# A change to a kernel

A Trainium2 kernel in Tile. Each change is traced through the code before it is run; then its result is given, and at the end why.

## The inputs

From the reference program:

~~~python
D_MODEL = 2048
BATCH = 1
SEQ = 256
DEPTH = 1
GRID_W = 64
HEAD_DIM = 128
NA_HEADS = 4
NA_WIN_R = 8
NA_WIN_C = 16
DA_HEADS = 4
DA_QK_DIM = 64
DA_V_DIM = 2 * DA_QK_DIM
DA_BLOCK = 128
GDN_HEADS = 8
GDN_DK = 128
GDN_DV = 128
GDN_CONV = 5
GDN_CHUNK = 64
N_BRANCHES = 3
FFN_HIDDEN = (((8 * D_MODEL + 2) // 3 + 255) // 256) * 256
RMS_EPS = 1e-6
NA_W = NA_HEADS * HEAD_DIM
DA_QK_W = DA_HEADS * 2 * DA_QK_DIM
DA_V_W = DA_HEADS * DA_V_DIM
GDN_K_W = GDN_HEADS * GDN_DK
GDN_V_W = GDN_HEADS * GDN_DV
GDN_CONV_CH = 2 * GDN_K_W + GDN_V_W
IN_SIZES = (NA_W, NA_W, NA_W, DA_QK_W, DA_QK_W, DA_V_W, GDN_K_W, GDN_K_W, GDN_V_W, GDN_V_W, 2 * GDN_HEADS, 2 * GDN_HEADS)
IN_WIDTH = sum(IN_SIZES)
kernel_name = "hybrid_natten_diffattn_gdn_block"
_drawn_inputs = setup_inputs
def setup_inputs(seed: int = 0) -> dict:
    key = jax.random.key(seed)
    ks = jax.random.split(key, 32)
    f32 = jnp.float32
    L, D = DEPTH, D_MODEL
    def nrm(k, shape, scale):
        return jax.random.normal(k, shape, f32) * scale
    dt = jnp.exp(jax.random.uniform(ks[18], (L, 2, GDN_HEADS), f32, math.log(1e-3), math.log(1e-1)))
    return {
        "x": nrm(ks[0], (BATCH, SEQ, D), 1.0),
        "c": nrm(ks[1], (BATCH, D), 1.0),
        "ada_w": nrm(ks[2], (L, D, 6 * D), 0.5 * D ** -0.5),
        "ada_b": nrm(ks[3], (L, 6 * D), 0.02),
        "norm1_g": 1.0 + nrm(ks[4], (L, D), 0.02),
        "norm2_g": 1.0 + nrm(ks[5], (L, D), 0.02),
        "w_in": nrm(ks[6], (L, D, IN_WIDTH), D ** -0.5),
        "gate_w": nrm(ks[7], (L, D, N_BRANCHES * D), D ** -0.5),
        "gate_b": nrm(ks[8], (L, N_BRANCHES * D), 0.1),
        "na_qnorm_g": 1.0 + nrm(ks[9], (L, HEAD_DIM), 0.02),
        "na_knorm_g": 1.0 + nrm(ks[10], (L, HEAD_DIM), 0.02),
        "na_rpb": nrm(ks[11], (L, NA_HEADS, 2 * NA_WIN_R - 1, 2 * NA_WIN_C - 1), 0.1),
        "da_qnorm_g": 1.0 + nrm(ks[12], (L, DA_QK_DIM), 0.02),
        "da_knorm_g": 1.0 + nrm(ks[13], (L, DA_QK_DIM), 0.02),
        "da_lambda": nrm(ks[14], (L, 4, DA_QK_DIM), 0.1),
        "da_subln_g": 1.0 + nrm(ks[15], (L, DA_V_DIM), 0.02),
        "gdn_conv_w": nrm(ks[16], (L, GDN_CONV, GDN_CONV_CH), GDN_CONV ** -0.5),
        "gdn_a_log": jnp.log(jax.random.uniform(ks[17], (L, 2, GDN_HEADS), f32, 1.0, 16.0)),
        "gdn_dt_bias": dt + jnp.log(-jnp.expm1(-dt)),
        "gdn_norm_g": 1.0 + nrm(ks[19], (L, GDN_DV), 0.02),
        "w_branch_a": nrm(ks[20], (L, NA_W, D), NA_W ** -0.5),
        "w_branch_b": nrm(ks[21], (L, DA_V_W, D), DA_V_W ** -0.5),
        "w_branch_c": nrm(ks[22], (L, GDN_V_W, D), GDN_V_W ** -0.5),
        "w_out": nrm(ks[23], (L, D, D), D ** -0.5),
        "ffn_w1": nrm(ks[24], (L, D, FFN_HIDDEN), D ** -0.5),
        "ffn_w3": nrm(ks[25], (L, D, FFN_HIDDEN), D ** -0.5),
        "ffn_w2": nrm(ks[26], (L, FFN_HIDDEN, D), FFN_HIDDEN ** -0.5),
    }
def setup_inputs(seed=0):
    import zlib
    import numpy as np
    out = dict(_drawn_inputs(seed))
    spreads = {}
    factors = {'norm1_g': 8.0,
     'norm2_g': 8.0,
     'gate_b': 8.0,
     'na_qnorm_g': 8.0,
     'na_knorm_g': 8.0,
     'na_rpb': 8.0,
     'da_qnorm_g': 8.0,
     'da_knorm_g': 8.0,
     'da_lambda': 5.346,
     'da_subln_g': 8.0,
     'gdn_norm_g': 8.0}
    for name, (base, spread) in spreads.items():
        noise = np.random.default_rng([zlib.crc32(name.encode()), seed]).standard_normal(out[name].shape)
        drawn = base * np.exp(spread * noise) if base else spread * noise
        out[name] = jnp.asarray(drawn.astype(out[name].dtype))
    for name, factor in factors.items():
        out[name] = (out[name] * factor).astype(out[name].dtype)
    return out
~~~

## The kernel

This version passes the check below. Parts that the changes do not touch are left out, as marked.

~~~python
import numpy as np
import concourse.bass as bass
from concourse import mybir
F32 = mybir.dt.float32
F32R = mybir.dt.float32r
AF = mybir.ActivationFunctionType
ALU = mybir.AluOpType
AX = mybir.AxisListType
PSUM = bass.MemoryType.PSUM
P = 128
T = 256
D = 2048
KT = 16
EPS = 1e-6
LAM_INIT = 0.2
SLICES = [2, 3, 4, 7]
SET_LNEXP = "natural_log_exp_and_others"
SET_SILU = "silu_and_others"
SET_SIGM = "sigmoid_and_others"
WIN_ORDER = ["c%d" % i for i in range(24)] + ["ba"] + ["z%d" % i for i in range(8)] \
    + ["n%d" % i for i in range(12)] + ["d%d" % i for i in range(12)]
V_ADAB, V_G1, V_G2, V_GB, V_CW, V_C = 0, 96, 112, 128, 176, 296
V_NAQ, V_NAK, V_DAQ, V_DAK, V_SUB, V_GN, V_ALOG, V_DTB = range(312, 320)
V_N = 320
C_ID, C_ONE, C_MEAN, C_BLK, C_TRIF, C_TRIB, C_XOR, C_RAMP = 0, 128, 256, 384, 512, 640, 768, 768 + 7 * 128
C_N = C_RAMP + 384
def slice_tiles():
    k0, res = 0, []
    for n in SLICES:
        res.append(list(range(k0, k0 + n)))
        k0 += n
    return res
def stream_plan():
    groups = []
    for s, ks in enumerate(slice_tiles()):
        for n in range(len(WIN_ORDER)):
            groups.append((("in", s, n), [("win", k, n) for k in ks]))
    for n in range(16):
# ... lines 39 to 56 left out
def ada_plan():
    res = []
    for ks in slice_tiles():
        cols = [k for k in ks] + [16 + k for k in ks]
        res.append((cols, max(1, 16 // len(cols))))
    for sec in (2, 3, 4, 5):
        for j in range(4):
            res.append(([16 * sec + 4 * j + i for i in range(4)], 4))
    return res
def hybrid_kernel(tc, xT, wst, ada, vec, cst, nab, lamv, out):
    nc = tc.nc
    from contextlib import ExitStack
    es = ExitStack()
    pool = lambda name, bufs, **k: es.enter_context(tc.tile_pool(name=name, bufs=bufs, **k))
    one = pool("one", 1)
    rawp = pool("raw", 3)
    whl = pool("whl", 3)
    pgp = pool("pg", 35)
    hpp = pool("hp", 3)
    ps = pool("ps", 4, space=PSUM)
    uid = [0]
    def nm(s):
        uid[0] += 1
        return "%s_%d" % (s, uid[0])
    def page(name, dt=F32):
        return pgp.tile([P, 1024], dt, tag="pg", name=nm(name))
    def half(name, dt=F32):
        return hpp.tile([P, 512], dt, tag="hp", name=nm(name))
    def psd():
        return ps.tile([P, 512], F32, tag="sd", name=nm("sd"))
    def pmm():
        return ps.tile([P, 512], F32, tag="mm", name=nm("mm"))
    def small(name, w):
        return one.tile([P, w], F32, name=nm(name))
    mm, act, V = nc.tensor.matmul, nc.scalar.activation, nc.vector
    tt, stt, ts = V.tensor_tensor, V.scalar_tensor_tensor, V.tensor_scalar
    nosync = mybir.DependencyInfo(mybir.DependencyClass.NoSync, mybir.DependencyReason.DATA)
    phase = {"gate": None, "ins": []}
    def special(i):
        if phase["gate"] is not None:
            tc.add_manual_dep(i.ins, phase["gate"].ins.name, nosync, reason="table phase")
        phase["ins"].append(i)
        return i
    def new_phase(name):
        g = nc.scalar.preload_act_table_set(name)
        for i in phase["ins"]:
            tc.add_manual_dep(g.ins, i.ins.name, nosync, reason="table phase")
        if phase["gate"] is not None:
            tc.add_manual_dep(g.ins, phase["gate"].ins.name, nosync, reason="table phase")
        phase["gate"], phase["ins"] = g, []
    def sact(*a, **k):
        return special(act(*a, **k))
    vt = small("vec", V_N)
    nc.scalar.dma_start(vt, vec)
    ct = small("cst", C_N)
    nc.scalar.dma_start(ct, cst)
    lamt = small("lam", 256)
    nc.scalar.dma_start(lamt, lamv)
    IDN, ONE, MEAN = ct[:, C_ID:C_ID + P], ct[:, C_ONE:C_ONE + P], ct[:, C_MEAN:C_MEAN + P]
    BLK, TRIF, TRIB = ct[:, C_BLK:C_BLK + P], ct[:, C_TRIF:C_TRIF + P], ct[:, C_TRIB:C_TRIB + P]
    eps = small("eps", 1)
    V.memset(eps, EPS)
    def col(i):
        return vt[:, i:i + 1]
    xpg = []
    for j in range(4):
        t = page("x")
        nc.sync.dma_start(t, xT[j])
        xpg.append(t)
    def tile_of(pages, k):
        return pages[k // 4][:, (k % 4) * T:(k % 4 + 1) * T]
    sc = small("sc", 16)
# ... lines 129 to 132 left out
    for cols, r in aplan:
        aoff.append(aoff[-1] + len(cols) * P * D)
    acc = {}
    def ada_units(gi):
        cols, r = aplan[gi]
        n = len(cols)
        nt = -(-16 // r)
        hf = -(-n // 2) if n * P > 1024 else n
        def unit(u):
            k0 = u * r
            rr = min(r, 16 - k0)
            raw = rawp.tile([P, 2048], F32, tag="raw", name=nm("araw"))
            o = aoff[gi] + k0 * P * n * P
            src = ada[o:o + P * rr * n * P].rearrange("(p f) -> p f", p=P)
            nc.sync.dma_start(raw[:, :rr * n * P], src)
            if u == 0:
                acc[gi] = [page("acc") for _ in range(-(-n // hf))]
            for kk in range(rr):
                k = k0 + kk
                for a, c0 in zip(acc[gi], range(0, n, hf)):
                    w = (min(n, c0 + hf) - c0) * P
                    src = raw[:, (kk * n + c0) * P:(kk * n + c0) * P + w]
                    if k == 0:
                        ts(a[:, :w], src, sc[:, 0:1], None, op0=ALU.mult)
                    else:
                        stt(a[:, :w], src, sc[:, k:k + 1], a[:, :w], op0=ALU.mult, op1=ALU.add)
            if u == nt - 1:
                pt = psd()
                for i in range(n):
                    a = acc[gi][i // hf]
                    mm(pt[:, i:i + 1], a[:, (i % hf) * P:(i % hf + 1) * P], ONE[:, 0:1], start=True, stop=True)
                i = 0
                while i < n:
                    j = i
                    while j + 1 < n and cols[j + 1] == cols[j] + 1:
                        j += 1
                    c = cols[i]
                    w = j - i + 1
                    tt(mod[:, c:c + w], pt[:, i:j + 1], vt[:, V_ADAB + c:V_ADAB + c + w], op=ALU.add)
                    i = j + 1
                del acc[gi]
        return [lambda u=u: unit(u) for u in range(nt)]
    for u in ada_units(0):
        u()
    new_phase(SET_LNEXP)
    rstd = small("rstd", T)
    def finish_rms(pt, dst):
        v = half("v")
        ts(v[:, :T], pt[:, :T], 1.0 / 16, EPS, op0=ALU.mult, op1=ALU.add)
        sact(dst, pt[:, :T], AF.Ln, bias=eps, scale=1.0 / 16)
        sact(dst, dst, AF.Exp, scale=-0.5)
        tt(v[:, T:], dst, dst, op=ALU.mult)
        stt(v[:, T:], v[:, T:], -0.5, v[:, :T], op0=ALU.mult, op1=ALU.mult)
        stt(dst, v[:, T:], 1.5, dst, op0=ALU.add, op1=ALU.mult)
    pt = psd()
    for j in range(4):
        sq = page("sq")
        act(sq, xpg[j], AF.Square)
        for i in range(4):
            mm(pt[:, :T], MEAN, sq[:, i * T:(i + 1) * T], start=(j + i == 0), stop=(j == 3 and i == 3))
    finish_rms(pt, rstd)
    G = small("G", 32)
    def make_h(hh, hl, pages, ks, r, sh, scl, g, goff):
        k0, w = ks[0], len(ks)
        stt(G[:, goff + k0:goff + k0 + w], mod[:, scl + k0:scl + k0 + w], 1.0,
            vt[:, g + k0:g + k0 + w], op0=ALU.add, op1=ALU.mult)
        for k in ks:
            t = half("ht")
            s = mod[:, sh + k:sh + k + 1]
            stt(t[:, :T], tile_of(pages, k), G[:, goff + k:goff + k + 1], r, op0=ALU.mult, op1=ALU.mult)
            hi = tile_of(hh, k)
            act(hi, t[:, :T], AF.Identity, bias=s)
            stt(tile_of(hl, k), t[:, :T], s, hi.bitcast(F32), op0=ALU.add, op1=ALU.subtract)
    def split(hi, lo, src):
        nc.scalar.copy(hi, src)
        tt(lo, src, hi.bitcast(F32), op=ALU.subtract)
    hh = [page("hh", F32R) for _ in range(4)]
    hl = [page("hl", F32R) for _ in range(4)]
    make_h(hh, hl, xpg, slice_tiles()[0], rstd, 0, 16, V_G1, 0)
    U = {}
    def upage(key):
        if key not in U:
            U[key] = page("u" + key)
        return U[key]
    def u_of(n):
        name = WIN_ORDER[n]
        if name == "ba":
            if "ba" not in U:
                U["ba"] = half("ba")
            return U["ba"][:, :T]
        i = int(name[1:])
        return upage(name[0] + str(i // 4))[:, (i % 4) * T:(i % 4 + 1) * T]
    ydict = {}
    def rms_page(u, lhs, g, mul=None, scale=1.0):
        sq = page("sq")
        act(sq, u, AF.Square)
        r = page("r")
        yield
        for j in range(2):
            pt = psd()
            mm(pt, lhs, sq[:, j * 512:(j + 1) * 512], start=True, stop=True)
            sact(r[:, j * 512:(j + 1) * 512], pt, AF.Ln, bias=eps)
        yield
        for j in range(2):
            s = slice(j * 512, (j + 1) * 512)
            sact(r[:, s], r[:, s], AF.Exp, scale=-0.5)
            stt(u[:, s], u[:, s], g, r[:, s], op0=ALU.mult, op1=ALU.mult)
            yield
    def to_tokens(u, dst, n=4):
        for j in range(2):
            pt = psd()
            for i in range(4):
                b = j * 4 + i
                nc.tensor.transpose(pt[:, i * P:(i + 1) * P], u[:, b * P:(b + 1) * P], IDN)
            nc.scalar.copy(dst[:, j * 512:(j + 1) * 512], pt)
            yield
    def transpose_p(p):
        pt = psd()
        for kt in range(2):
            for qt in range(2):
                nc.tensor.transpose(pt[:, kt * T + qt * P:kt * T + (qt + 1) * P],
                                    p[:, qt * T + kt * P:qt * T + (kt + 1) * P], IDN)
        r = half("pT")
        nc.scalar.copy(r, pt)
        return r
    def na_side():
        bias = [page("nab") for _ in range(2)]
        for j in range(2):
            nc.gpsimd.dma_start(bias[j], nab[j])
        q, k, v = U["n0"], U["n1"], U["n2"]
        yield from rms_page(q, MEAN, col(V_NAQ))
        yield from rms_page(k, MEAN, col(V_NAK))
        vt_ = page("vtok")
        yield from to_tokens(v, vt_)
        yh, yl = page("yah", F32R), page("yal", F32R)
        ydict["a"] = (yh, yl)
        st = small("nast", 32)
        for h in range(4):
            pt = psd()
            for qt in range(2):
                mm(pt[:, qt * T:(qt + 1) * T], q[:, h * T + qt * P:h * T + (qt + 1) * P],
                   k[:, h * T:(h + 1) * T], start=True, stop=True)
            s = half("s")
            stt(s, pt, float(P) ** -0.5, bias[h // 2][:, (h % 2) * 512:(h % 2 + 1) * 512], op0=ALU.mult, op1=ALU.add)
            yield
            m, z = st[:, h * 8:h * 8 + 2], st[:, h * 8 + 2:h * 8 + 4]
            V.tensor_reduce(m, s[:].rearrange("p (a b) -> p a b", a=2), AX.X, ALU.max, negate=True)
            for qt in range(2):
                w = slice(qt * T, (qt + 1) * T)
                sact(s[:, w], s[:, w], AF.Exp, bias=m[:, qt:qt + 1], accum_out=z[:, qt:qt + 1])
            yield
            V.reciprocal(z, z)
            for qt in range(2):
                w = slice(qt * T, (qt + 1) * T)
                ts(s[:, w], s[:, w], z[:, qt:qt + 1], None, op0=ALU.mult)
            pT = transpose_p(s)
            yield
            po = psd()
            for kt in range(2):
                mm(po[:, :T], vt_[:, (h * 2 + kt) * P:(h * 2 + kt + 1) * P], pT[:, kt * T:(kt + 1) * T],
                   start=(kt == 0), stop=(kt == 1))
            split(yh[:, h * T:(h + 1) * T], yl[:, h * T:(h + 1) * T], po[:, :T])
            yield
    def lam_side():
        lt = small("lt", 132)
        for j in range(2):
            tt(lt[:, j * 64:(j + 1) * 64], lamt[:, j * 128:j * 128 + 64], lamt[:, j * 128 + 64:j * 128 + 128], op=ALU.mult)
        V.tensor_reduce(lt[:, 128:130], lt[:, 0:128].rearrange("p (a b) -> p a b", a=2), AX.X, ALU.add)
        sact(lt[:, 128:130], lt[:, 128:130], AF.Exp)
        stt(lt[:, 130:131], lt[:, 128:129], LAM_INIT, lt[:, 129:130], op0=ALU.add, op1=ALU.subtract)
        ts(lt[:, 131:132], col(V_SUB), 1.0 - LAM_INIT, None, op0=ALU.mult)
        ydict["lam"] = lt[:, 130:131]
        ydict["sub"] = lt[:, 131:132]
    def da_side():
        q, k, v = U["d0"], U["d1"], U["d2"]
        lam_side()
        g8 = small("g8", 1)
        ts(g8, col(V_DAQ), 0.125, None, op0=ALU.mult)
        yield from rms_page(q, BLK, g8)
        yield from rms_page(k, BLK, col(V_DAK))
        vt_ = page("vtok")
        yield from to_tokens(v, vt_)
        yh, yl = page("ybh", F32R), page("ybl", F32R)
        ydict["b"] = (yh, yl)
        st = small("dast", 64)
        o = page("o")
        c0 = ct[:]
        ramp = bass.AP(c0.tensor, c0.offset + C_RAMP, [list(c0.ap[0]), [P, 2], [1, T]])
        for h in range(4):
            a = half("a")
            maps, zs = [], []
            for m in range(2):
                pt = psd()
                for qt in range(2):
                    mm(pt[:, (1 - qt) * T:(2 - qt) * T], q[m * 64:(m + 1) * 64, h * T + qt * P:h * T + (qt + 1) * P],
                       k[m * 64:(m + 1) * 64, h * T:(h + 1) * T], start=True, stop=True)
                s = half("s")
                s3, p3 = s[:].rearrange("p (a b) -> p a b", a=2), pt[:].rearrange("p (a b) -> p a b", a=2)
                stt(s3, ramp, -(2.0 ** (-2 * (h + 1))), p3, op0=ALU.mult, op1=ALU.add)
                yield
                b0 = h * 16 + m * 8
                mx, z = st[:, b0:b0 + 2], st[:, b0 + 2:b0 + 4]
                V.tensor_reduce(mx, s3, AX.X, ALU.max, negate=True)
                for j in range(2):
                    w = slice(j * T, (j + 1) * T)
                    sact(s[:, w], s[:, w], AF.Exp, bias=mx[:, j:j + 1], accum_out=z[:, j:j + 1])
                yield
                V.reciprocal(z, z)
                maps.append(s)
                zs.append(z)
            tt(zs[1], zs[1], ydict["lam"].broadcast_to([P, 2]), op=ALU.mult)
            for j in range(2):
                w = slice(j * T, (j + 1) * T)
                ts(maps[1][:, w], maps[1][:, w], zs[1][:, j:j + 1], None, op0=ALU.mult)
                stt(a[:, (1 - j) * T:(2 - j) * T], maps[0][:, w], zs[0][:, j:j + 1], maps[1][:, w],
                    op0=ALU.mult, op1=ALU.subtract)
            yield
            pT = transpose_p(a)
            yield
            po = psd()
            for kt in range(2):
                mm(po[:, :T], vt_[:, (h * 2 + kt) * P:(h * 2 + kt + 1) * P], pT[:, kt * T:(kt + 1) * T],
                   start=(kt == 0), stop=(kt == 1))
            nc.scalar.copy(o[:, h * T:(h + 1) * T], po[:, :T])
            yield
        yield from rms_page(o, MEAN, ydict["sub"])
        for j in range(2):
            s = slice(j * 512, (j + 1) * 512)
            split(yh[:, s], yl[:, s], o[:, s])
            yield
    def conv_side(page_i):
        u = U["c%d" % page_i]
        for i in range(4):
            t = page_i * 4 + i
            src = u[:, i * T:(i + 1) * T]
            a = half("cv")
            ts(a[:, :T], src, col(V_CW + t * 5 + 2), None, op0=ALU.mult)
            for tap in (0, 1, 3, 4):
                d = tap - 2
                lo, hi = max(0, -d), T - max(0, d)
                stt(a[:, lo:hi], src[:, lo + d:hi + d], col(V_CW + t * 5 + tap), a[:, lo:hi], op0=ALU.mult, op1=ALU.add)
            sact(src, a[:, :T], AF.Silu)
            yield
    def z_side():
        for j in range(2):
            u = U["z%d" % j]
            for s in (slice(0, 512), slice(512, 1024)):
                sact(u[:, s], u[:, s], AF.Silu)
            yield
    gd = {}
    def bcast(colap, n):
        return colap.unsqueeze(2).broadcast_to([P, n, P])
    def three(t, n=4):
        return t.rearrange("p (h n) -> p h n", h=n)
    def gdn_small():
        ba = U["ba"]
        x = half("gx")
        gb = half("gb")
        V.memset(gb[:, :T], 0.0)
        b, al, w = ba[0:16, :T], ba[32:48, :T], x[0:16, :T]
        sact(w, b, AF.Exp, scale=-1.0)
        ts(w, w, 1.0, None, op0=ALU.add)
        V.reciprocal(gb[0:16, :T], w)
        xa, xb = x[32:48, :T], x[32:48, T:]
        ts(al, al, vt[32:48, V_DTB:V_DTB + 1], None, op0=ALU.add)
        act(xa, al, AF.Abs)
        sact(xa, xa, AF.Exp, scale=-1.0)
        sact(xa, xa, AF.Ln, bias=1.0)
        stt(xb, al, 0.0, xa, op0=ALU.max, op1=ALU.add)
        ea = small("ea", 1)
        sact(ea[32:48, :], vt[32:48, V_ALOG:V_ALOG + 1], AF.Exp)
        ts(gb[32:48, :T], xb, ea[32:48, :], -1.0, op0=ALU.mult, op1=ALU.mult)
        yield
        gt = small("gt", 96)
        pt = psd()
        for c in range(2):
            nc.tensor.transpose(pt[:, c * P:(c + 1) * P], gb[:, c * P:(c + 1) * P], IDN)
        V.tensor_copy(gt[:].rearrange("p (c n) -> p c n", c=2), pt[:, :T].rearrange("p (c n) -> p c n", c=2)[:, :, 0:48])
        yield
        pt = psd()
        for c in range(2):
            g0 = c * 48 + 32
            mm(pt[:, c * 32:c * 32 + 8], TRIF, gt[:, g0:g0 + 8], start=True, stop=True)
            mm(pt[:, c * 32 + 8:c * 32 + 16], TRIB, gt[:, g0 + 8:g0 + 16], start=True, stop=True)
            mm(pt[:, c * 32 + 16:c * 32 + 32], ONE, gt[:, g0:g0 + 16], start=True, stop=True)
        gc = small("gc", 64)
        V.tensor_copy(gc, pt[:, :64])
        g3 = gc[:].rearrange("p (c n) -> p c n", c=2)
        beg, ekt = small("beg", 32), small("ekt", 32)
        b3, e3 = beg[:].rearrange("p (c n) -> p c n", c=2), ekt[:].rearrange("p (c n) -> p c n", c=2)
        sact(b3, g3[:, :, 0:16], AF.Exp)
        tt(b3, b3, gt[:].rearrange("p (c n) -> p c n", c=2)[:, :, 0:16], op=ALU.mult)
        tt(e3, g3[:, :, 16:32], g3[:, :, 0:16], op=ALU.subtract)
        sact(ekt, ekt, AF.Exp)
        gd.update(gt=gt, gc=gc, beg=beg, ekt=ekt)
        yield
    def gdn_norms(hg):
        yield from rms_page(U["c%d" % hg], ONE, float(P) ** -0.5)
        yield from rms_page(U["c%d" % (2 + hg)], ONE, 1.0)
    def gdn_decay(hg, c):
        gt, gc = gd["gt"], gd["gc"]
# ... lines 434 to 452 left out
        tt(d2, d1, tb, op=ALU.min)
        tt(d1, d1, tb, op=ALU.max)
        sact(d2, d2, AF.Exp)
        sact(d1, d1, AF.Exp, scale=-1.0)
# ... lines 457 to 459 left out
    def gdn_prep(hg, c):
        gt = gd["gt"]
# ... lines 462 to 472 left out
        def blk(t, i):
            return t[:, i * T + c * P:i * T + (c + 1) * P]
# ... lines 475 to 480 left out
        A = d1
        tt(A, d1, pk, op=ALU.mult)
        tt(A, A, bm, op=ALU.mult)
        gd[("A", hg, c)] = A
        kq = page("kq")
        tt(d2, d2, pq, op=ALU.mult)
# ... lines 487 to 489 left out
        yield
    def sel(t, b, i=None):
        a = t[:]
        n, off = (256 // b, a.offset) if i is None else (64 // b, a.offset + i * P)
        return bass.AP(a.tensor, off, [list(a.ap[0]), [2 * b, n], [512 + b, 2], [1, b]])
    def nat(t, b):
        return t.rearrange("p (n f b) -> p n f b", f=2, b=b)
    def gdn_inverse(hg, c):
        A = gd.pop(("A", hg, c))
        X, Y = page("X"), page("Y")
        ib = IDN.unsqueeze(1).broadcast_to([P, 8, P])
        nc.gpsimd.tensor_copy(three(X[:], 8), ib)
        nc.gpsimd.tensor_copy(three(Y[:], 8), ib)
        yield
        for l in range(7):
            b = 1 << l
            msk = ct[:, C_XOR + l * P:C_XOR + (l + 1) * P].unsqueeze(1).broadcast_to([P, 4, P])
            q = half("q")
            if l == 0:
                nc.gpsimd.tensor_tensor(three(q[:]), three(A), msk, op=ALU.mult)
                r = psd()
                for i in range(4):
                    nc.tensor.transpose(r[:, i * P:(i + 1) * P], q[:, i * P:(i + 1) * P], IDN)
                nc.gpsimd.tensor_tensor(sel(X, b), sel(X, b), nat(q[:], b), op=ALU.subtract)
                tt(sel(Y, b), sel(Y, b), nat(r[:], b), op=ALU.subtract)
# ... lines 515 to 536 left out
        gt = gd["gt"]
# ... lines 538 to 540 left out
        def blk(t, i):
            return t[:, i * T + c * P:i * T + (c + 1) * P]
# ... lines 543 to 559 left out
        Y, vb, kk = gd.pop(("Y", hg, c)), gd.pop(("vb", hg, c)), gd.pop(("kk", hg, c))
# ... lines 561 to 569 left out
        pt = psd()
# ... lines 571 to 574 left out
        pt = psd()
# ... lines 576 to 608 left out
    def gdn_final(hg):
        o = gd.pop(("o", hg))
        yield from rms_page(o, MEAN, col(V_GN))
        yh, yl = page("ych", F32R), page("ycl", F32R)
        z = U["z%d" % hg]
        for s in (slice(0, 512), slice(512, 1024)):
            tt(o[:, s], o[:, s], z[:, s], op=ALU.mult)
            split(yh[:, s], yl[:, s], o[:, s])
            yield
        ydict["c%d" % hg] = (yh, yl)
    def both(a, b):
        while a or b:
            if a and next(a, "end") == "end":
                a = None
            yield
            if b and next(b, "end") == "end":
                b = None
            yield
    def gdn_early():
        for hg in range(2):
            yield from gdn_norms(hg)
        for hg in range(2):
            for c in range(2):
                yield from gdn_decay(hg, c)
# ... lines 633 to 645 left out
    side = []
    def run_side(n):
        while n > 0 and side:
            if next(side[0], "end") == "end":
                side.pop(0)
            else:
                n -= 1
    def flush():
        while side:
            run_side(1 << 30)
    plan = stream_plan()
    tiles = []
    for gi, (key, tl) in enumerate(plan):
# ... lines 659 to 662 left out
    def load(ch):
        if ch in raws or ch >= nhalf // 2:
            return
        t = rawp.tile([P, 2048], F32, tag="raw", name=nm("raw"))
        nc.sync.dma_start(t, wst[ch])
        raws[ch] = t
    def conv(hx):
        if hx in convs or hx >= nhalf:
            return
        load(hx // 2)
        src = raws[hx // 2][:, (hx % 2) * 1024:(hx % 2 + 1) * 1024]
        a = whl.tile([P, 1024], F32R, tag="wh", name=nm("wh"))
        b = whl.tile([P, 1024], F32R, tag="wl", name=nm("wl"))
        split(a, b, src)
        convs[hx] = (a, b)
    gstate = {}
    pages = {}
    x2 = []
    def operands(key):
        t = key[0]
        if t in ("in", "ga", "gb", "gc"):
            return hh, hl
        if t == "pa":
            return [ydict["a"][0]], [ydict["a"][1]]
        if t == "pb":
            return [ydict["b"][0]], [ydict["b"][1]]
        if t == "pc":
            return [ydict["c0"][0], ydict["c1"][0]], [ydict["c0"][1], ydict["c1"][1]]
        if t == "out":
            return pages["mh"], pages["ml"]
        if t in ("f1", "f3"):
            return pages["h2h"], pages["h2l"]
        return pages["hidh"], pages["hidl"]
    def gate_page(name, n):
        l = pages.setdefault(name, [])
        if n // 4 == len(l):
            l.append(page(name))
        return tile_of(l, n)
    def rpage(name, n):
        l = pages.setdefault(name, [])
        if n // 4 == len(l):
            l.append(page(name, F32R))
        return tile_of(l, n)
    def evac(key, pt):
        t, n = key[0], key[-1]
        p = pt[:, :T]
        if t == "in":
            u = u_of(n)
            if key[1] == 0:
                nc.scalar.copy(u, p)
            else:
                tt(u, u, p, op=ALU.add)
        elif t == "ga":
            act(gate_page("ga", n), p, AF.Identity, bias=col(V_GB + n))
        elif t == "gb":
            pages["gb"] = half("gb")
            sact(pages["gb"][:, :T], p, AF.Sigmoid, bias=col(V_GB + 16 + n))
        elif t == "gc":
            sact(gate_page("gc", n), p, AF.Sigmoid, bias=col(V_GB + 32 + n))
        elif t == "pa":
            m = tile_of(pages["ga"], n)
            tt(m, m, p, op=ALU.mult)
        elif t == "pb":
            g, m = pages["gb"], tile_of(pages["ga"], n)
            tt(g[:, T:], g[:, :T], p, op=ALU.mult)
            tt(m, m, g[:, T:], op=ALU.add)
        elif t == "pc":
            g, m = tile_of(pages["gc"], n), tile_of(pages["ga"], n)
            tt(g, g, p, op=ALU.mult)
            tt(m, m, g, op=ALU.add)
            split(rpage("mh", n), rpage("ml", n), m)
        elif t == "out":
            x1 = tile_of(x2, n)
            stt(x1, p, mod[:, 32 + n:33 + n], x1, op0=ALU.mult, op1=ALU.add)
            sq = half("sq2")
            act(sq[:, :T], x1, AF.Square)
            if n == 0:
                pages["ss"] = psd()
            mm(pages["ss"][:, :T], MEAN, sq[:, :T], start=(n == 0), stop=(n == 15))
        elif t == "f1":
            s = half("sl")
            sact(s[:, :T], p, AF.Silu)
            pages["sl"] = s
        elif t == "f3":
            s = pages["sl"]
            tt(s[:, T:], s[:, :T], p, op=ALU.mult)
            split(rpage("hidh", n), rpage("hidl", n), s[:, T:])
        elif t == "f2":
            x1 = tile_of(x2, n)
            stt(x1, p, mod[:, 80 + n:81 + n], x1, op0=ALU.mult, op1=ALU.add)
            nc.scalar.dma_start(out[n], x1)
    def before(key):
        t, n = key[0], key[-1]
        if t == "in" and n == 0 and key[1] > 0:
            make_h(hh, hl, xpg, slice_tiles()[key[1]], rstd, 0, 16, V_G1, 0)
        if t == "in" and key[1] == 3 and n == 0:
            new_phase(SET_SILU)
        if t == "ga" and n == 0:
            xpg.clear()
        if t == "pa" and n == 0:
            flush()
            new_phase(SET_SIGM)
            for pgt in pages["ga"]:
                sact(pgt, pgt, AF.Sigmoid)
            side.append(gdn_main())
        if t == "pc" and n == 0:
            flush()
            for j in range(4):
                tl = page("x")
                nc.gpsimd.dma_start(tl, xT[j])
                x2.append(tl)
        if t == "f1" and n == 0:
            finish_rms(pages["ss"], rstd)
            pages["h2h"] = [page("h2h", F32R) for _ in range(4)]
            pages["h2l"] = [page("h2l", F32R) for _ in range(4)]
            new_phase(SET_SILU)
            make_h(pages["h2h"], pages["h2l"], x2, list(range(16)), rstd, 48, 64, V_G2, 16)
    def after(key):
        t, n = key[0], key[-1]
        if t == "in" and key[1] == 3:
            name = WIN_ORDER[n]
            if name[0] == "c" and int(name[1:]) % 4 == 3:
                side.append(conv_side(int(name[1:]) // 4))
            elif name == "z7":
                side.append(z_side())
            elif name == "n0":
                flush()
                new_phase(SET_LNEXP)
                side.append(gdn_small())
            elif name == "n11":
                side.append(na_side())
            elif name == "d11":
                side.append(da_side())
                side.append(gdn_early())
    first = {}
    for i, (gi, _, _) in enumerate(tiles):
        first.setdefault(plan[gi][0], i // 16)
    hooks = {}
    def spread(units, c0, c1):
        for i, u in enumerate(units):
            hooks.setdefault(c0 + i * (c1 - c0) // len(units), []).append(u)
    for s in range(1, 4):
        c0, c1 = first[("in", s - 1, 0)], first[("in", s, 0)]
        spread(ada_units(s), c0, c0 + max(1, (c1 - c0) * 9 // 10))
    rest = [u for g in range(4, 16) for u in ada_units(g)]
    spread(rest, first[("pa", 0)], first[("out", 12)])
    rest = [u for g in range(16, 20) for u in ada_units(g)]
    spread(rest, first[("f1", 2)], first[("f2", 0)])
    LA = 2
# ... lines 812 to 818 left out
        wh, wl = convs.pop(hx)
# ... lines 820 to 839 left out
def pack(inputs):
    f = {k: np.asarray(v) for k, v in inputs.items()}
    f32 = np.float32
    r = {}
    r["xT"] = np.ascontiguousarray(
        f["x"][0].T.reshape(4, 4, P, T).transpose(0, 2, 1, 3).reshape(4, P, 1024))
    win = f["w_in"][0]
    o = np.cumsum([0, 512, 512, 512, 512, 512, 512, 1024, 1024, 1024, 1024, 16, 16])
    ba = np.zeros((D, P), f32)
    ba[:, 0:16] = win[:, o[10]:o[11]]
    ba[:, 32:48] = win[:, o[11]:o[12]]
    cols = np.concatenate([win[:, o[6]:o[9]], ba, win[:, o[9]:o[10]], win[:, :o[6]]], axis=1)
    ws = {"win": cols, "gate": f["gate_w"][0], "wa": f["w_branch_a"][0], "wb": f["w_branch_b"][0],
          "wc": f["w_branch_c"][0], "wout": f["w_out"][0], "w1": f["ffn_w1"][0], "w3": f["ffn_w3"][0],
          "w2": f["ffn_w2"][0]}
    tl = [t for _, g in stream_plan() for t in g]
    wst = np.empty((len(tl) // 16, P, 16, P), f32)
    for i, (w, k, n) in enumerate(tl):
        wst[i // 16, :, i % 16, :] = ws[w][k * P:(k + 1) * P, n * P:(n + 1) * P]
    r["wst"] = wst.reshape(len(tl) // 16, P, 2048)
    aw = f["ada_w"][0].reshape(16, P, 96, P)
    parts = []
# ... lines 862 to 875 left out
    vec[:, V_DAQ] = np.tile(f["da_qnorm_g"][0], 2)
    vec[:, V_DAK] = np.tile(f["da_knorm_g"][0], 2)
# ... lines 878 to 881 left out
    r["vec"] = vec
    i = np.arange(P)
    cst = np.zeros((P, C_N), f32)
    cst[:, C_ID:C_ID + P] = np.eye(P)
    cst[:, C_ONE:C_ONE + P] = 1.0
    cst[:, C_MEAN:C_MEAN + P] = 1.0 / P
    cst[:, C_BLK:C_BLK + P] = (i[:, None] // 64 == i[None] // 64) / 64.0
    cst[:, C_TRIF:C_TRIF + P] = i[:, None] <= i[None]
    cst[:, C_TRIB:C_TRIB + P] = i[:, None] >= i[None]
    for l in range(7):
        cst[:, C_XOR + l * P:C_XOR + (l + 1) * P] = ((i[:, None] >> l) ^ (i[None] >> l)) == 1
    cst[:, C_RAMP:C_RAMP + 384] = np.abs(i[:, None] + 128 - np.arange(384)[None])
    r["cst"] = cst
    tok = np.arange(T)
    row, cl = tok // 64, tok % 64
    st = np.clip(cl - 8, 0, 48)
    dr = row[None] - row[:, None] + 7
    dc = cl[None] - cl[:, None]
# ... lines 900 to 905 left out
_NAMES = ["xT", "wst", "ada", "vec", "cst", "nab", "lamv"]
def kernel(**inputs):
# ... lines 908 to 912 left out
    args = [nc.dram_tensor(n, arrays[n].shape, F32, kind="ExternalInput").ap() for n in _NAMES]
    args.append(nc.dram_tensor("out", (16, P, T), F32, kind="ExternalOutput").ap())
# ... lines 915 to 920 left out
~~~

## The check

Each version is built for the chip and then run in the instruction-level simulator with its race detector on. The run must end, and the outputs must be finite and agree with the reference within bounds. A version can fail by a data race, a semaphore race, a deadlock, NaN or inf, wrong values, a read of memory that it has not written, or a refusal by the build. The simulator fills memory that was never written with NaN and refuses most reads of bytes that still belong to an earlier tile. Tile gives a tile its slot at its first write; tiles of one tag take their slots in the order in which the code first writes them, while other ready work may be reordered; a deadlock over slots is found when the kernel is built.

## Change 1, to the kernel above

~~~diff
--- before.py
+++ after.py
@@ -14,15 +14,17 @@
 EPS = 1e-6
 LAM_INIT = 0.2
 SLICES = [2, 3, 4, 7]
+NPAGE, NHALF, NLATE = 33, 4, 4
 SET_LNEXP = "natural_log_exp_and_others"
 SET_SILU = "silu_and_others"
 SET_SIGM = "sigmoid_and_others"
-WIN_ORDER = ["c%d" % i for i in range(24)] + ["ba"] + ["z%d" % i for i in range(8)] \
-    + ["n%d" % i for i in range(12)] + ["d%d" % i for i in range(12)]
+WIN_ORDER = ["ba"] + ["z%d" % i for i in range(8)]
+for _i in range(12):
+    WIN_ORDER += ["c%d" % (2 * _i), "n%d" % _i, "c%d" % (2 * _i + 1), "d%d" % _i]
 V_ADAB, V_G1, V_G2, V_GB, V_CW, V_C = 0, 96, 112, 128, 176, 296
 V_NAQ, V_NAK, V_DAQ, V_DAK, V_SUB, V_GN, V_ALOG, V_DTB = range(312, 320)
 V_N = 320
-C_ID, C_ONE, C_MEAN, C_BLK, C_TRIF, C_TRIB, C_XOR, C_RAMP = 0, 128, 256, 384, 512, 640, 768, 768 + 7 * 128
+C_ID, C_BLK, C_TRIF, C_TRIB, C_XOR, C_RAMP = 0, 128, 256, 384, 512, 512 + 7 * 128
 C_N = C_RAMP + 384
 def slice_tiles():
     k0, res = 0, []
@@ -71,23 +73,28 @@
     one = pool("one", 1)
     rawp = pool("raw", 3)
     whl = pool("whl", 3)
-    pgp = pool("pg", 35)
-    hpp = pool("hp", 3)
+    mtp = pool("mt", 3)
+    pgp = [pool("pg", NPAGE)]
     ps = pool("ps", 4, space=PSUM)
+    side_es = ExitStack()
+    sdp = side_es.enter_context(tc.tile_pool(name="sdp", bufs=1))
+    hpp = side_es.enter_context(tc.tile_pool(name="hp", bufs=NHALF))
     uid = [0]
     def nm(s):
         uid[0] += 1
         return "%s_%d" % (s, uid[0])
     def page(name, dt=F32):
-        return pgp.tile([P, 1024], dt, tag="pg", name=nm(name))
+        return pgp[-1].tile([P, 1024], dt, tag="pg", name=nm(name))
     def half(name, dt=F32):
         return hpp.tile([P, 512], dt, tag="hp", name=nm(name))
+    def quarter(name):
+        return mtp.tile([P, T], F32, tag="mt", name=nm(name))
     def psd():
         return ps.tile([P, 512], F32, tag="sd", name=nm("sd"))
     def pmm():
         return ps.tile([P, 512], F32, tag="mm", name=nm("mm"))
-    def small(name, w):
-        return one.tile([P, w], F32, name=nm(name))
+    def small(name, w, p=None):
+        return (p or one).tile([P, w], F32, name=nm(name))
     mm, act, V = nc.tensor.matmul, nc.scalar.activation, nc.vector
     tt, stt, ts = V.tensor_tensor, V.scalar_tensor_tensor, V.tensor_scalar
     nosync = mybir.DependencyInfo(mybir.DependencyClass.NoSync, mybir.DependencyReason.DATA)
@@ -108,11 +115,13 @@
         return special(act(*a, **k))
     vt = small("vec", V_N)
     nc.scalar.dma_start(vt, vec)
-    ct = small("cst", C_N)
-    nc.scalar.dma_start(ct, cst)
-    lamt = small("lam", 256)
-    nc.scalar.dma_start(lamt, lamv)
-    IDN, ONE, MEAN = ct[:, C_ID:C_ID + P], ct[:, C_ONE:C_ONE + P], ct[:, C_MEAN:C_MEAN + P]
+    om = small("om", 2 * P)
+    ONE, MEAN = om[:, :P], om[:, P:]
+    V.memset(MEAN, 1.0 / P)
+    V.memset(ONE, 1.0)
+    ct = small("cst", C_N, sdp)
+    lamt = small("lam", 256, sdp)
+    IDN = ct[:, C_ID:C_ID + P]
     BLK, TRIF, TRIB = ct[:, C_BLK:C_BLK + P], ct[:, C_TRIF:C_TRIF + P], ct[:, C_TRIB:C_TRIB + P]
     eps = small("eps", 1)
     V.memset(eps, EPS)
@@ -147,20 +156,25 @@
             nc.sync.dma_start(raw[:, :rr * n * P], src)
             if u == 0:
                 acc[gi] = [page("acc") for _ in range(-(-n // hf))]
+                if gi == 0:
+                    acc[gi] = [acc[gi][0][:, :512], acc[gi][0][:, 512:]]
             for kk in range(rr):
                 k = k0 + kk
-                for a, c0 in zip(acc[gi], range(0, n, hf)):
+                for j, c0 in enumerate(range(0, n, hf)):
+                    a = acc[gi][k % 2 if gi == 0 else j]
                     w = (min(n, c0 + hf) - c0) * P
                     src = raw[:, (kk * n + c0) * P:(kk * n + c0) * P + w]
-                    if k == 0:
-                        ts(a[:, :w], src, sc[:, 0:1], None, op0=ALU.mult)
+                    if k == 0 or (gi == 0 and k == 1):
+                        ts(a[:, :w], src, sc[:, k:k + 1], None, op0=ALU.mult)
                     else:
                         stt(a[:, :w], src, sc[:, k:k + 1], a[:, :w], op0=ALU.mult, op1=ALU.add)
             if u == nt - 1:
                 pt = psd()
                 for i in range(n):
-                    a = acc[gi][i // hf]
-                    mm(pt[:, i:i + 1], a[:, (i % hf) * P:(i % hf + 1) * P], ONE[:, 0:1], start=True, stop=True)
+                    l = acc[gi] if gi == 0 else [acc[gi][i // hf]]
+                    for j, a in enumerate(l):
+                        mm(pt[:, i:i + 1], a[:, (i % hf) * P:(i % hf + 1) * P], ONE[:, 0:1],
+                           start=(j == 0), stop=(j == len(l) - 1))
                 i = 0
                 while i < n:
                     j = i
@@ -172,18 +186,16 @@
                     i = j + 1
                 del acc[gi]
         return [lambda u=u: unit(u) for u in range(nt)]
-    for u in ada_units(0):
-        u()
     new_phase(SET_LNEXP)
     rstd = small("rstd", T)
     def finish_rms(pt, dst):
-        v = half("v")
-        ts(v[:, :T], pt[:, :T], 1.0 / 16, EPS, op0=ALU.mult, op1=ALU.add)
+        v, y = quarter("v"), quarter("y")
+        ts(v, pt[:, :T], 1.0 / 16, EPS, op0=ALU.mult, op1=ALU.add)
         sact(dst, pt[:, :T], AF.Ln, bias=eps, scale=1.0 / 16)
         sact(dst, dst, AF.Exp, scale=-0.5)
-        tt(v[:, T:], dst, dst, op=ALU.mult)
-        stt(v[:, T:], v[:, T:], -0.5, v[:, :T], op0=ALU.mult, op1=ALU.mult)
-        stt(dst, v[:, T:], 1.5, dst, op0=ALU.add, op1=ALU.mult)
+        tt(y, dst, dst, op=ALU.mult)
+        stt(y, y, -0.5, v, op0=ALU.mult, op1=ALU.mult)
+        stt(dst, y, 1.5, dst, op0=ALU.add, op1=ALU.mult)
     pt = psd()
     for j in range(4):
         sq = page("sq")
@@ -191,18 +203,22 @@
         for i in range(4):
             mm(pt[:, :T], MEAN, sq[:, i * T:(i + 1) * T], start=(j + i == 0), stop=(j == 3 and i == 3))
     finish_rms(pt, rstd)
+    for u in ada_units(0):
+        u()
+    nc.scalar.dma_start(ct, cst)
+    nc.scalar.dma_start(lamt, lamv)
     G = small("G", 32)
     def make_h(hh, hl, pages, ks, r, sh, scl, g, goff):
         k0, w = ks[0], len(ks)
         stt(G[:, goff + k0:goff + k0 + w], mod[:, scl + k0:scl + k0 + w], 1.0,
             vt[:, g + k0:g + k0 + w], op0=ALU.add, op1=ALU.mult)
         for k in ks:
-            t = half("ht")
+            t = quarter("ht")
             s = mod[:, sh + k:sh + k + 1]
-            stt(t[:, :T], tile_of(pages, k), G[:, goff + k:goff + k + 1], r, op0=ALU.mult, op1=ALU.mult)
+            stt(t, tile_of(pages, k), G[:, goff + k:goff + k + 1], r, op0=ALU.mult, op1=ALU.mult)
             hi = tile_of(hh, k)
-            act(hi, t[:, :T], AF.Identity, bias=s)
-            stt(tile_of(hl, k), t[:, :T], s, hi.bitcast(F32), op0=ALU.add, op1=ALU.subtract)
+            act(hi, t, AF.Identity, bias=s)
+            stt(tile_of(hl, k), t, s, hi.bitcast(F32), op0=ALU.add, op1=ALU.subtract)
     def split(hi, lo, src):
         nc.scalar.copy(hi, src)
         tt(lo, src, hi.bitcast(F32), op=ALU.subtract)
@@ -218,12 +234,12 @@
         name = WIN_ORDER[n]
         if name == "ba":
             if "ba" not in U:
-                U["ba"] = half("ba")
-            return U["ba"][:, :T]
+                U["ba"] = small("ba", T, sdp)
+            return U["ba"]
         i = int(name[1:])
         return upage(name[0] + str(i // 4))[:, (i % 4) * T:(i % 4 + 1) * T]
     ydict = {}
-    def rms_page(u, lhs, g, mul=None, scale=1.0):
+    def rms_page(u, lhs, g, newton=False):
         sq = page("sq")
         act(sq, u, AF.Square)
         r = page("r")
@@ -231,11 +247,18 @@
         for j in range(2):
             pt = psd()
             mm(pt, lhs, sq[:, j * 512:(j + 1) * 512], start=True, stop=True)
-            sact(r[:, j * 512:(j + 1) * 512], pt, AF.Ln, bias=eps)
+            s = slice(j * 512, (j + 1) * 512)
+            if newton:
+                ts(sq[:, s], pt, EPS, None, op0=ALU.add)
+            sact(r[:, s], pt, AF.Ln, bias=eps)
         yield
         for j in range(2):
             s = slice(j * 512, (j + 1) * 512)
             sact(r[:, s], r[:, s], AF.Exp, scale=-0.5)
+            if newton:
+                tt(sq[:, s], sq[:, s], r[:, s], op=ALU.mult)
+                stt(sq[:, s], sq[:, s], -0.5, r[:, s], op0=ALU.mult, op1=ALU.mult)
+                stt(r[:, s], sq[:, s], 1.5, r[:, s], op0=ALU.add, op1=ALU.mult)
             stt(u[:, s], u[:, s], g, r[:, s], op0=ALU.mult, op1=ALU.mult)
             yield
     def to_tokens(u, dst, n=4):
@@ -258,15 +281,15 @@
     def na_side():
         bias = [page("nab") for _ in range(2)]
         for j in range(2):
-            nc.gpsimd.dma_start(bias[j], nab[j])
+            nc.sync.dma_start(bias[j], nab[j])
         q, k, v = U["n0"], U["n1"], U["n2"]
-        yield from rms_page(q, MEAN, col(V_NAQ))
-        yield from rms_page(k, MEAN, col(V_NAK))
+        yield from rms_page(q, MEAN, col(V_NAQ), True)
+        yield from rms_page(k, MEAN, col(V_NAK), True)
         vt_ = page("vtok")
         yield from to_tokens(v, vt_)
         yh, yl = page("yah", F32R), page("yal", F32R)
         ydict["a"] = (yh, yl)
-        st = small("nast", 32)
+        st = small("nast", 32, sdp)
         for h in range(4):
             pt = psd()
             for qt in range(2):
@@ -294,7 +317,7 @@
             split(yh[:, h * T:(h + 1) * T], yl[:, h * T:(h + 1) * T], po[:, :T])
             yield
     def lam_side():
-        lt = small("lt", 132)
+        lt = small("lt", 132, sdp)
         for j in range(2):
             tt(lt[:, j * 64:(j + 1) * 64], lamt[:, j * 128:j * 128 + 64], lamt[:, j * 128 + 64:j * 128 + 128], op=ALU.mult)
         V.tensor_reduce(lt[:, 128:130], lt[:, 0:128].rearrange("p (a b) -> p a b", a=2), AX.X, ALU.add)
@@ -306,15 +329,15 @@
     def da_side():
         q, k, v = U["d0"], U["d1"], U["d2"]
         lam_side()
-        g8 = small("g8", 1)
+        g8 = small("g8", 1, sdp)
         ts(g8, col(V_DAQ), 0.125, None, op0=ALU.mult)
-        yield from rms_page(q, BLK, g8)
-        yield from rms_page(k, BLK, col(V_DAK))
+        yield from rms_page(q, BLK, g8, True)
+        yield from rms_page(k, BLK, col(V_DAK), True)
         vt_ = page("vtok")
         yield from to_tokens(v, vt_)
         yh, yl = page("ybh", F32R), page("ybl", F32R)
         ydict["b"] = (yh, yl)
-        st = small("dast", 64)
+        st = small("dast", 64, sdp)
         o = page("o")
         c0 = ct[:]
         ramp = bass.AP(c0.tensor, c0.offset + C_RAMP, [list(c0.ap[0]), [P, 2], [1, T]])
@@ -399,11 +422,11 @@
         sact(xa, xa, AF.Exp, scale=-1.0)
         sact(xa, xa, AF.Ln, bias=1.0)
         stt(xb, al, 0.0, xa, op0=ALU.max, op1=ALU.add)
-        ea = small("ea", 1)
+        ea = small("ea", 1, sdp)
         sact(ea[32:48, :], vt[32:48, V_ALOG:V_ALOG + 1], AF.Exp)
         ts(gb[32:48, :T], xb, ea[32:48, :], -1.0, op0=ALU.mult, op1=ALU.mult)
         yield
-        gt = small("gt", 96)
+        gt = small("gt", 96, sdp)
         pt = psd()
         for c in range(2):
             nc.tensor.transpose(pt[:, c * P:(c + 1) * P], gb[:, c * P:(c + 1) * P], IDN)
@@ -415,10 +438,10 @@
             mm(pt[:, c * 32:c * 32 + 8], TRIF, gt[:, g0:g0 + 8], start=True, stop=True)
             mm(pt[:, c * 32 + 8:c * 32 + 16], TRIB, gt[:, g0 + 8:g0 + 16], start=True, stop=True)
             mm(pt[:, c * 32 + 16:c * 32 + 32], ONE, gt[:, g0:g0 + 16], start=True, stop=True)
-        gc = small("gc", 64)
+        gc = small("gc", 64, sdp)
         V.tensor_copy(gc, pt[:, :64])
         g3 = gc[:].rearrange("p (c n) -> p c n", c=2)
-        beg, ekt = small("beg", 32), small("ekt", 32)
+        beg, ekt = small("beg", 32, sdp), small("ekt", 32, sdp)
         b3, e3 = beg[:].rearrange("p (c n) -> p c n", c=2), ekt[:].rearrange("p (c n) -> p c n", c=2)
         sact(b3, g3[:, :, 0:16], AF.Exp)
         tt(b3, b3, gt[:].rearrange("p (c n) -> p c n", c=2)[:, :, 0:16], op=ALU.mult)
@@ -498,8 +521,8 @@
         A = gd.pop(("A", hg, c))
         X, Y = page("X"), page("Y")
         ib = IDN.unsqueeze(1).broadcast_to([P, 8, P])
-        nc.gpsimd.tensor_copy(three(X[:], 8), ib)
-        nc.gpsimd.tensor_copy(three(Y[:], 8), ib)
+        nc.scalar.copy(three(X[:], 8), ib)
+        nc.scalar.copy(three(Y[:], 8), ib)
         yield
         for l in range(7):
             b = 1 << l
@@ -676,6 +699,7 @@
         split(a, b, src)
         convs[hx] = (a, b)
     gstate = {}
+    late = []
     pages = {}
     x2 = []
     def operands(key):
@@ -715,8 +739,8 @@
         elif t == "ga":
             act(gate_page("ga", n), p, AF.Identity, bias=col(V_GB + n))
         elif t == "gb":
-            pages["gb"] = half("gb")
-            sact(pages["gb"][:, :T], p, AF.Sigmoid, bias=col(V_GB + 16 + n))
+            pages["gb"] = quarter("gb")
+            sact(pages["gb"], p, AF.Sigmoid, bias=col(V_GB + 16 + n))
         elif t == "gc":
             sact(gate_page("gc", n), p, AF.Sigmoid, bias=col(V_GB + 32 + n))
         elif t == "pa":
@@ -724,8 +748,8 @@
             tt(m, m, p, op=ALU.mult)
         elif t == "pb":
             g, m = pages["gb"], tile_of(pages["ga"], n)
-            tt(g[:, T:], g[:, :T], p, op=ALU.mult)
-            tt(m, m, g[:, T:], op=ALU.add)
+            tt(g, g, p, op=ALU.mult)
+            tt(m, m, g, op=ALU.add)
         elif t == "pc":
             g, m = tile_of(pages["gc"], n), tile_of(pages["ga"], n)
             tt(g, g, p, op=ALU.mult)
@@ -734,19 +758,19 @@
         elif t == "out":
             x1 = tile_of(x2, n)
             stt(x1, p, mod[:, 32 + n:33 + n], x1, op0=ALU.mult, op1=ALU.add)
-            sq = half("sq2")
-            act(sq[:, :T], x1, AF.Square)
+            sq = quarter("sq2")
+            act(sq, x1, AF.Square)
             if n == 0:
                 pages["ss"] = psd()
-            mm(pages["ss"][:, :T], MEAN, sq[:, :T], start=(n == 0), stop=(n == 15))
+            mm(pages["ss"][:, :T], MEAN, sq, start=(n == 0), stop=(n == 15))
         elif t == "f1":
-            s = half("sl")
-            sact(s[:, :T], p, AF.Silu)
+            s = quarter("sl")
+            sact(s, p, AF.Silu)
             pages["sl"] = s
         elif t == "f3":
             s = pages["sl"]
-            tt(s[:, T:], s[:, :T], p, op=ALU.mult)
-            split(rpage("hidh", n), rpage("hidl", n), s[:, T:])
+            tt(s, s, p, op=ALU.mult)
+            split(rpage("hidh", n), rpage("hidl", n), s)
         elif t == "f2":
             x1 = tile_of(x2, n)
             stt(x1, p, mod[:, 80 + n:81 + n], x1, op0=ALU.mult, op1=ALU.add)
@@ -769,8 +793,12 @@
             flush()
             for j in range(4):
                 tl = page("x")
-                nc.gpsimd.dma_start(tl, xT[j])
+                nc.sync.dma_start(tl, xT[j])
                 x2.append(tl)
+        if t == "out" and n == 0:
+            side_es.close()
+            late.append(tc.tile_pool(name="late", bufs=NLATE))
+            pgp.append(es.enter_context(late[0]))
         if t == "f1" and n == 0:
             finish_rms(pages["ss"], rstd)
             pages["h2h"] = [page("h2h", F32R) for _ in range(4)]
@@ -785,15 +813,10 @@
                 side.append(conv_side(int(name[1:]) // 4))
             elif name == "z7":
                 side.append(z_side())
-            elif name == "n0":
+            elif name == "d11":
                 flush()
                 new_phase(SET_LNEXP)
-                side.append(gdn_small())
-            elif name == "n11":
-                side.append(na_side())
-            elif name == "d11":
-                side.append(da_side())
-                side.append(gdn_early())
+                side.extend([na_side(), gdn_small(), da_side(), gdn_early()])
     first = {}
     for i, (gi, _, _) in enumerate(tiles):
         first.setdefault(plan[gi][0], i // 16)
@@ -848,7 +871,9 @@
     ba = np.zeros((D, P), f32)
     ba[:, 0:16] = win[:, o[10]:o[11]]
     ba[:, 32:48] = win[:, o[11]:o[12]]
-    cols = np.concatenate([win[:, o[6]:o[9]], ba, win[:, o[9]:o[10]], win[:, :o[6]]], axis=1)
+    part = {"c": win[:, o[6]:o[9]], "z": win[:, o[9]:o[10]], "n": win[:, :o[3]], "d": win[:, o[3]:o[6]]}
+    cols = np.concatenate([ba if n == "ba" else part[n[0]][:, int(n[1:]) * P:(int(n[1:]) + 1) * P]
+                           for n in WIN_ORDER], axis=1)
     ws = {"win": cols, "gate": f["gate_w"][0], "wa": f["w_branch_a"][0], "wb": f["w_branch_b"][0],
           "wc": f["w_branch_c"][0], "wout": f["w_out"][0], "w1": f["ffn_w1"][0], "w3": f["ffn_w3"][0],
           "w2": f["ffn_w2"][0]}
@@ -883,8 +908,6 @@
     i = np.arange(P)
     cst = np.zeros((P, C_N), f32)
     cst[:, C_ID:C_ID + P] = np.eye(P)
-    cst[:, C_ONE:C_ONE + P] = 1.0
-    cst[:, C_MEAN:C_MEAN + P] = 1.0 / P
     cst[:, C_BLK:C_BLK + P] = (i[:, None] // 64 == i[None] // 64) / 64.0
     cst[:, C_TRIF:C_TRIF + P] = i[:, None] <= i[None]
     cst[:, C_TRIB:C_TRIB + P] = i[:, None] >= i[None]
~~~

### Trace

1. Hunks in order.
- Header: adds `NPAGE, NHALF, NLATE = 33, 4, 4`; `WIN_ORDER` starts with `ba` and the z columns, then interleaves c, n, c, d; the constant table loses ONE and MEAN.
- Pools: tag `pg` has 33 slots instead of 35, held in a list `pgp`; new `mt` (3 slots of 1 KiB); `sdp` and `hp` (4 slots) sit on `side_es`; `page` uses `pgp[-1]`.
- Constants: ONE and MEAN are memset into `om`; the `ct` and `lamt` DMAs move later.
- `ada_units`: group 0 accumulates in two halves of a page.
- `finish_rms`, `make_h`: use `quarter`; ada group 0 runs after the first rms.
- `u_of`, `rms_page`: `ba` moves to `sdp`; an optional Newton step is added.
- Side generators: small tiles move to `sdp`; the bias DMA goes to sync; the X and Y fills go to ScalarE.
- `evac`: halves become quarters, some updated in place.
- `before`: x2 loads go to sync; at `out` n=0 `side_es` closes and pool `late` (4 slots) is appended to `pgp`.
- `after`: side work starts at `d11`.
- `pack`: columns follow `WIN_ORDER`, and `cst` is shortened.

2. `WIN_ORDER` against the packed weights. The list has 1+8+48 = 57 entries, the same count as before. `pack` builds `cols` by walking the same list, and `part["n"]` and `part["d"]` are the old first 1536 and next 1536 columns. Stream tile n is therefore column block n of that list in both places. The last entry is `d11`, preceded by `c23`, so when `d11` triggers, all c, n, d, z and `ba` evacuations and all six `conv_side` generators have already been queued. `flush()` then runs them under the Silu set before `new_phase(SET_LNEXP)`. The order is consistent.

3. Ada group 0. cols = [0,1,16,17], n=4, r=4, nt=4, hf=4. At k=0 `a` is columns 0:512 of the page, at k=1 it is columns 512:1024; both take the `ts` initialisation. k=2 adds to the first, k=15 to the second. At the end column i takes two matmuls, start on j=0 and stop on j=1. Does the next column's start destroy the previous column? The Trainium skill's PSUM page states that the first-matmul flag clears bits over the bank and leaves the data, and column i is complete before column i+1 starts. For other groups `l` has one entry, so both flags are set on one matmul, as before. Sound.

4. Are the constants written before use? `om` is memset on VectorE ahead of the first `MEAN` and `ONE` matmuls. `ct` is filled by `nc.scalar.dma_start(ct, cst)` after ada group 0; its readers (IDN, BLK, TRIF, TRIB, the XOR masks, ramp) are all in side generators, traced later. `C_N` is 512+896+384 = 1792 in both the layout and `pack`. Nothing is read early.

5. Newton step. `sq` receives v = ms+eps after its half has been read by the matmul. Then sq becomes v·r, then -0.5·v·r·r, then r·(1.5 - 0.5·v·r²). That is the right iteration. `stt` and `ts` each read one PSUM operand at most. `finish_rms` makes the same computation with `v` and `y`, two of the three `mt` slots.

6. SBUF space, since the old total is close to the limit (about 208 KiB). New: raw 24576, whl 24576, mt 3072, pg 33·4096 = 135168, together 187392. hp adds 8192. `one` from the printed names, with `mod` taken as 96 words: vec 1280, om 1024, eps 32, sc 64, mod 384, rstd 1024, G 128, giving 3936. `sdp`: cst 7168, lam 1024, ba 1024, nast 128, lt 544, g8 32, dast 256, ea 32, gt 384, gc 256, beg and ekt 256, giving 11104. The sum is 210624, so about 2,200 bytes are free, apart from small tiles in left-out lines. After `side_es.close()`, 19296 bytes are released and `late` needs 4·4096 = 16384. That fits too.

7. Is anything from `sdp` or `hp` used after the close? The close comes at `out` n=0; `pc` n=0 has already called `flush()`. The later code (`out`, `f1`, `f3`, `f2`, `finish_rms`, `make_h`, ada) uses `quarter`, `page`, ONE, MEAN, `vt`, `mod`. No printed line asks for `half` after that point. `sdp` and `hp` are also the last pools opened before `late`, so the release is in stack order.

8. Who allocates pages after the close? `page` returns `pgp[-1].tile(...)`, and `pgp.append(es.enter_context(late[0]))` makes the last element the pool of `NLATE` = 4 slots. Does anything return `pgp` to the first pool? The diff contains no pop, and the left-out lines are unaltered lines of a file in which `pgp` was a single pool. The hunk offsets also agree (785 to 813, five lines fewer, then 848 to 871), so there is no further edit. Every later `page` therefore comes from four slots, although the 33-slot pool remains allocated.

9. Demand on those four slots. From `out` n=0 to `out` n=12 some ada groups may allocate `acc` there; each is released after its matmuls, so this moves on. At `f1` n=0 the code calls `page("h2h", F32R)` four times and `page("h2l", F32R)` four times. Slots are given at first write, so `make_h` over k=0..15 decides:
- k=0: h2h[0] takes slot 1, then h2l[0] takes slot 2. k=1 to 3 write the same two.
- k=4: h2h[1] takes slot 3, h2l[1] takes slot 4. k=5 to 7 write the same two.
- k=8: `act(hi, t, ...)` first writes h2h[2] and needs a fifth slot.

10. Can a slot be released by then? h2h[0] is released only after its last reader. `operands` returns `pages["h2h"], pages["h2l"]` for every `f1` and `f3` group, and FFN_HIDDEN = 5632 gives 44 column tiles each. The first such group contracts over all 16 k tiles, so it cannot finish without h2h[2] and h2h[3]; the last readers of h2h[0] are in later groups still. The write of h2h[2] waits for the release of one of the first four pages, and that release waits for matmuls that read h2h[2]. The cycle is closed whatever the schedule, because slots of one tag go out in code order.

11. Does the demand afterwards matter? `hidh` and `hidl` would need 11 pages each as well, through `rpage`, again from `late`. That only enlarges the shortage.

12. Remaining places, briefly. In `pb`, `tt(g, g, p)` in place reads and writes the same elements with unit step, so there is no shifted overlap. `f3` does the same with `sl`; one `mt` slot is held from `f1` to `f3`. The 33-slot pool during the side work cannot be totalled, since parts of the gdn generators and the main loop are left out; a shortage there would also be a deadlock. The bodies of `gdn_first` and `gdn_main` are not judged.

13. Weighing. The printed arithmetic, operands and space show no earlier fault. The certain one is the eight h2 pages drawn from a four-slot pool, which are all live together; the build should find the cycle while placing h2h[2]. The forecast is a deadlock over slots.

Verdict before the run: it deadlocks (chance of passing: 3 in 100).

### Result

The version deadlocked.

~~~text
DeadlockException: Deadlock detected!
Tile h2h_1641_11271 (needed by I-11313, InstActivation from kernel.py::220) is waiting for a slot of tag 'pg' of pool 'late' (bufs=4); all of that tag's slots are held by h2h_1639_11269, h2h_1640_11270, h2l_1643_11273, h2l_1644_11274.
Tile ht_1658_11323 (needed by I-11324, InstTensorScalarPtr from kernel.py::218) is waiting for a slot of tag 'mt' of pool 'mt' (bufs=3); all of that tag's slots are held by ht_1655_11311, ht_1656_11315, ht_1657_11319.
Tile wh_1676_11464 (needed by I-11466, InstTensorCopy from kernel.py::223) is waiting for a slot of tag 'wh' of pool 'whl' (bufs=3); all of that tag's slots are held by wh_1631_11223, wh_1664_11368, wh_1671_11429.
Tile raw_1690_11592 (needed by I-11593, InstDMACopy from kernel.py::690) is waiting for a slot of tag 'raw' of pool 'raw' (bufs=3); all of that tag's slots are held by araw_1688_11585, raw_1675_11462, raw_1682_11523.
If the tiles on a line above must be live at the same time, raise bufs= for their tag or give some of them another tag.
  line 938, in kernel: with _tile.TileContext(nc) as tc:
~~~

## Trying a fix

Steps 8 to 10 found it: h2h_1641 is the third h2h page, and the four holders are h2h_1639, h2h_1640, h2l_1643 and h2l_1644, filling bufs=4. The mt, whl and raw lines follow from that stall. `pgp` must return to the 33-slot pool after `h2h`.

~~~diff
--- before.py
+++ after.py
@@ -803,4 +803,5 @@
             finish_rms(pages["ss"], rstd)
             pages["h2h"] = [page("h2h", F32R) for _ in range(4)]
+            pgp.pop()
             pages["h2l"] = [page("h2l", F32R) for _ in range(4)]
             new_phase(SET_SILU)
~~~

The four `h2h` pages fill `late` exactly; `h2l`, `hidh`, `hidl` and the last `acc` pages come from `pg`. There x2 4, `h2l` 4 and hidden 22 make 30, leaving three of 33 slots for one four-column `acc` at a time. Earlier `acc` pages in `late` end with their groups. SBUF totals are unchanged. The remaining risk is a value or race fault that the failed build hid, chiefly in left-out lines. Chance of passing: 88 in 100.

The patched version passed the check.

The pass confirms that four `h2h` pages fit `late` and that 33 `pg` slots carry the rest; the patched version was not run on a chip. The patch cures the fault: it ends the wait cycle and writes no new dependency. It gives up no part of the change; the pool `late` still serves any `acc` page asked for from `out` n=0, and then `h2h`.

## Why change 1 failed

Tile gives a tile its slot at its first write, and tiles of one tag are first written in code order; both rules come with the check. A tag's slots are counted per pool, as the message shows. Of the pages that must be live together, those drawn from one pool must therefore fit its slots. Before the change `page` had one pool of 35 slots, so the eight h2 pages never met a smaller one.

On a chip. The build stops while the instructions are being ordered, so no program exists and nothing reaches a chip.

The trace in hindsight. The forecast was right. Steps 8 to 10 decided it, and they hold. Step 5 reads as if `sq` took the last Newton value, which the code writes to `r`; nothing rests on that. Step 1's "side work starts at `d11`" is too wide: `after` still queues `conv_side` and `z_side` earlier. Step 10's "contracts over all 16 k tiles" rests on the left-out part of `stream_plan`, but the printed `evac` bears it out: it applies Silu to each `f1` sum at once and keeps no partial sum. Step 12 names `gdn_first`, which no printed line shows. On step 12's doubt about the 33-slot pool, the message names no tile that waits for pool `pg`, and the patched version shows that 33 pages suffice.

To carry over. When a change switches the pool behind a shared allocation helper partway through a kernel, list every later caller of the helper, and count the tiles live together against the new pool's slots in order of first write.
